# A change to a kernel

A Trainium2 kernel in raw Bass. Each change is traced through the code before it is run; then its result is given, and at the end why.

## The inputs

From the reference program:

~~~python
D_MODEL = 2048
BATCH = 1
SEQ = 256
DEPTH = 2
N_A_LAYERS = max(DEPTH // 2, 1)
N_B_LAYERS = DEPTH - N_A_LAYERS
SSM_EXPAND = 2
D_INNER = SSM_EXPAND * D_MODEL
SSM_HEAD_DIM = 64
SSM_HEADS = D_INNER // SSM_HEAD_DIM
SSM_GROUPS = 8
D_STATE = 128
D_CONV = 4
CHUNK = 128
GN = SSM_GROUPS * D_STATE
CONV_DIM = D_INNER + 2 * GN
D_IN_PROJ = D_INNER + CONV_DIM + SSM_HEADS
ATT_HEAD_DIM = 64
ATT_HEADS = D_MODEL // ATT_HEAD_DIM
KV_HEADS = 4
Q_PER_KV = ATT_HEADS // KV_HEADS
Q_WIDTH = ATT_HEADS * ATT_HEAD_DIM
KV_WIDTH = KV_HEADS * ATT_HEAD_DIM
WINDOW = 128
ROT_DIM = ATT_HEAD_DIM // 4
ROPE_THETA = 500000.0
ALPHA = (2.0 * DEPTH) ** 0.25
BETA = (8.0 * DEPTH) ** -0.25
EPS = 1e-5
DEPTH_2 = 1
N_MIXERS = 2
GRID_W = 64
NA_HEADS = 16
NA_HEAD_DIM = D_MODEL // NA_HEADS
WIN_H = 8
WIN_W = 16
ML_PROJ_FACTOR = 2
ML_INNER = ML_PROJ_FACTOR * D_MODEL
ML_HEADS = 4
ML_HEAD_DIM = ML_INNER // ML_HEADS
ML_QKV_BLOCK = 4
ML_CONV_K = 4
ML_CHUNK = 64
MLP_HIDDEN = 4 * D_MODEL
def setup_inputs(seed=0):
    out = dict(first_inputs(seed))
    for name, value in second_inputs(seed + 1).items():
        if name != "x":
            out[name + "_2"] = value
    return out
def setup_inputs(seed=0):
    import zlib
    import numpy as np
    out = dict(_drawn_inputs(seed))
    spreads = {}
    factors = {'a_conv_b': 5.252,
     'a_norm_w': 7.383,
     'kv_b': 8.0,
     'b_q_bias': 8.0,
     'b_sinks': 8.0,
     'norm_mix_2': 7.775,
     'norm_mlp_2': 9.415,
     'na_q_gain_2': 8.0,
     'na_k_gain_2': 8.0,
     'na_rel_bias_2': 2.903}
    for name, (base, spread) in spreads.items():
        noise = np.random.default_rng([zlib.crc32(name.encode()), seed]).standard_normal(out[name].shape)
        drawn = base * np.exp(spread * noise) if base else spread * noise
        out[name] = __import__('jax').numpy.asarray(drawn.astype(out[name].dtype))
    for name, factor in factors.items():
        out[name] = (out[name] * factor).astype(out[name].dtype)
    return out
~~~

## The kernel

This version passes the check below. Parts that the changes do not touch are left out, as marked.

~~~python
import numpy as np
import concourse.bass as bass
from concourse import mybir
from concourse.alu_op_type import AluOpType as ALU
from contextlib import ExitStack
F32 = mybir.dt.float32
F32R = mybir.dt.float32r
I32 = mybir.dt.int32
ACT = mybir.ActivationFunctionType
AX = mybir.AxisListType
P = 128
T = 256
# ... lines 13 to 18 left out
SPAN = 40
KEYS = 4 * SPAN
EDGE = 4 * (SPAN - 32)
MAGIC = 12582912.0
CST = {"ident": (0, 128), "causal": (128, 384), "swa": (512, 384), "invf": (896, 8)}
CST_N = 904
# ... lines 25 to 32 left out
    before = np.where(i[None, :] <= i[:, None], 0.0, NEG)
# ... lines 34 to 49 left out
def plan():
# ... lines 51 to 79 left out
    for half in range(2):
        woven(features("w1", 16 * half, "w_1"), features("w1", 16 * half + 1, "w_1"))
        for n in range(2, 16):
            slots.extend(features("w1", 16 * half + n, "w_1"))
        held_back(*[unit("w2", 4 * half + n, "w_2", 64 * half + 16 * n, 32, apart="end" if half and n == 3 else None) for n in range(4)])
    visits = []
    i = 0
    while i < len(slots):
# ... lines 88 to 99 left out
        elif units[u].apart == "start" and j == 0:
# ... lines 101 to 108 left out
        elif units[u].apart == "end" and j == n - NH:
# ... lines 110 to 113 left out
        elif j == n - 1:
# ... lines 115 to 119 left out
def marks(units, slots, visits):
    last = {}
    for v, (_, _, products) in enumerate(visits):
        for m, (i, k, t, p) in enumerate(products):
# ... lines 124 to 127 left out
    for n, at in enumerate(sorted(set(last.values()))):
        count[at] = n + 1
    for key, at in last.items():
# ... lines 131 to 143 left out
    def advance(orders, done, reach, limit=None):
# ... lines 145 to 159 left out
            high.append(("w", on["high"], None))
            on["high"] += 1
    for i in range(1, 4):
        advance(out[0], 0, i + 1)
    done = 0
    for orders, (i, limit, _) in zip(out, visits):
        done = min(i, done + 2)
        advance(orders, done, done + (NL if i > 3 else 5), limit)
    return out
UNITS, SLOTS, VISITS = plan()
MARK, USED, END, AT = marks(UNITS, SLOTS, VISITS)
FEED = feed(SLOTS, VISITS)
INDEX = {(x.stage, x.n): u for u, x in enumerate(UNITS)}
ORDER = [(g, n) for g in range(GROUPS) for n in ("B", "C", "x0", "x1", "x2", "x3", "z0", "z1", "z2", "z3")]
def ended(stage, n, half=1):
    return AT[INDEX[stage, n], half]
# ... lines 176 to 182 stand in the diff
TURNED = turned_tiles()
TURNED_AT = {(k, t): n + 1 for n, (ks, ts) in enumerate(TURNED) for k in ks for t in ts}
SEMS = ("act", "dve",
        "second", "high", "low", "weights", "x_high", "x_low",
        "par", "cst", "wd", "wd_high", "wd_low", "cwb",
        "ones", "dt_raw", "dt_in", "dt_e", "dt_al", "dt", "dt_t", "dt_tok", "da", "cum_ps", "cum_sb", "decs", "cum_out", "cum_in",
        "part", "sum", "ev", "conv", "tanh", "made", "cb_ps", "cb", "xc_ps", "xc", "dec", "mm", "y_ps", "ysum", "gated", "sq", "ssum", "ms", "rr", "rr_ps", "yn",
        "y_high", "y_low",
        "xres", "x1_out", "x1_in", "gb", "kvb", "res", "centred", "ln_ps", "ln_ev", "ln_high", "ln_low", "affine", "cols", "pos", "rope",
        "kv", "krows", "kt_ps", "kt", "qb0", "qb1", "qadd", "roped", "qt_ps", "qt", "sc_ps", "sm", "es", "e_es", "ex", "pn", "pt_ps", "pt", "o_ps", "ot",
        "gpart", "gsum", "g_tanh", "g_z", "g_high", "g_low",
        "squares", "r1", "r2", "v2", "zeros", "bias0", "bias1", "hsq", "hr", "hn", "kq_ps", "kq_t", "s2_ps", "s2", "nm2", "ex2", "pn2", "p2_ps", "p2", "edges", "o2_ps",
        "o_high", "o_low", "x3r", "x3_out", "x3_in", "x3_ps", "x3_high", "x3_low",
        "hpart", "hsum", "hsqr", "h_high", "h_low", "w2r", "out")
class Waits:
    def __init__(self, eng, own=None):
        self.eng, self.mine, self.seen, self.told = eng, own, {}, 0
    def wait_ge(self, sem, n):
        if self.seen.get(sem.name, 0) < n:
            self.eng.wait_ge(sem, n)
            self.seen[sem.name] = n
    def own(self, instruction):
        instruction.then_inc(self.mine, 1)
        self.told += 1
        return self.told
# ... lines 208 to 210 left out
    def at(self, visit, steps):
        self.work.append([visit, steps])
# ... lines 213 to 223 left out
def build(nc, a):
    ctx = ExitStack()
    with ctx:
        S = {name: ctx.enter_context(nc.semaphore("s_" + name)) for name in SEMS}
# ... lines 228 to 241 left out
        ps = ctx.enter_context(nc.psum_tensor("ps", [P, 8, 512], F32))
# ... lines 243 to 256 left out
        cst = keep("cst", [P, CST_N])
# ... lines 258 to 296 left out
        kt = Region(area.at, 4096)("kt", [P, 4, T])
# ... lines 298 to 305 left out
        ot = area("ot", [P, 16, T])
        qt = area("qt", [P, 2, 512])
        qT = area("qT", [P, 4, T])
        qb = area("qb", [P, 2, 512])
        sms = att("sms", [P, 8, 384])
        red = att("red", [P, 2, 5, 4, 2])
        pts = [att(f"pt{i}", [P, 384]) for i in range(2)] + [area(f"pt{i}", [P, 384]) for i in range(2, 4)]
        area = Region(REST, RESTN)
        bias = area("bias", [P, 2, 4, 2 * KEYS])
# ... lines 315 to 329 left out
        def C(name):
            o, n = CST[name]
            return cst[:, o:o + n]
# ... lines 333 to 337 left out
        ident = C("ident")
# ... lines 339 to 376 left out
        def halves(i):
            return [slice(0, 512), slice(512, 1024)] if i == 0 else [slice(0, 1024)]
        def high_at(i, k=1):
            return i + 2 if i or k else 1
        def in_reach(i):
            return sm2[:, i, :].rearrange("p (t z) -> p t z", t=2)
        def by_columns(z):
            return z.rearrange("p k (r c) -> p k c r", r=4)
        def in_columns(z):
            return z.rearrange("p k (c r) -> p k c r", r=4)
        def by_rows(z):
            return z.rearrange("p k (c r) -> p k r c", r=4)
        def in_rows(z):
            return z.rearrange("p k (r c) -> p k r c", r=4)
        def chunk(k):
# ... lines 392 to 401 stand in the diff
            both = ps[:, 6 + k % 4 // 2, :].rearrange("p (k t) -> p k t", k=2)
            hi, lo = (z[:, k:k + 2, :] for z in (ohi, olo))
            return both, hi, lo
        def sync_program(eng):
            w = Waits(eng)
            side = Side()
            def fetch(kind, i, n):
                if kind == "x":
                    k = slice(i, i + n)
                    eng.dma_start(xraw[:, k, :], a["xt"][:, k, :]).then_inc(s_x[chunk(i)], 16)
                    return
                c = halves(i)[n or 0]
                if i >= NL:
                    w.wait_ge(S["weights"], USED[i - NL])
                u, j = SLOTS[i]
# ... lines 417 to 425 left out
            for v, orders in enumerate(FEED):
                for order in orders[0]:
                    fetch(*order)
                if v == 4:
                    eng.dma_start(par[:, :], a["par"]).then_inc(S["par"], 16)
                    eng.dma_start(cst[:, :], a["cst"]).then_inc(S["cst"], 16)
# ... lines 432 to 435 left out
        def gpsimd_program(eng):
# ... lines 437 to 449 left out
            for n, name in enumerate(("ln_g", "ln_b")):
# ... lines 451 to 457 left out
            w.wait_ge(S["affine"], 8)
# ... lines 459 to 465 left out
            w.wait_ge(S["ot"], 8)
            for n, name in enumerate(("ln_g", "ln_b")):
# ... lines 468 to 470 left out
            for n in range(4):
                if n > 1:
                    w.wait_ge(S["s2"], 4 * (n - 2) + 4)
                eng.dma_start(bias[:, n % 2, :, :].rearrange("p h k -> p (h k)"), a["bias"][n, :, :]).then_inc(S[f"bias{n % 2}"], 16)
# ... lines 475 to 483 left out
        def scalar_program(eng):
# ... lines 485 to 487 left out
            def act(func, out, x, **kw):
                return eng.activation(out, x, func, **kw)
            def copy(out, x, **kw):
                return eng.activation(out, x, ACT.Copy, **kw)
            def high(kind, i, n):
                if kind == "x":
                    k = slice(i, i + n)
                    w.wait_ge(s_x[chunk(i)], 16)
                    copy(xhi[:, k, :], xraw[:, k, :]).then_inc(S["x_high"], 1)
# ... lines 497 to 501 left out
                copy(whi[:, i % NH, c], raw[:, i % NL, c]).then_inc(S["high"], 1)
            def time_steps():
                w.wait_ge(S["wd"], 16)
                copy(wdhl[:, :, 0, :], wd[:, :, :]).then_inc(S["wd_high"], 1)
# ... lines 506 to 510 left out
                act(ACT.Exp, e1, e1, scale=-1.0).then_inc(S["dt_e"], 1)
                w.wait_ge(S["par"], 16)
                act(ACT.Exp, al, R("alog", rows=64)).then_inc(S["dt_al"], 1)
            def copy_others(u, out, columns=False, rows=False):
# ... lines 515 to 517 left out
                if columns:
                    return copy(in_columns(out), by_columns(others))
                if rows:
                    return copy(in_rows(out), by_rows(others))
                return copy(out, others)
            def in_proj(n):
# ... lines 524 to 529 left out
                for b, (g, x) in enumerate(blocks_of[n]):
                    if x[0] == "z":
                        w.wait_ge(S["gated"], 4 * (g - 1) + int(x[1]) + 1)
                        copy(place(g, x), sums[:, n % 2, b, :], scale=0.5).then_inc(S["ev"], 1)
# ... lines 534 to 540 left out
                    act(ACT.Identity, place(g, x), sums[:, n % 2, b, :], bias=shift, scale=t[3]).then_inc(S["ev"], 1)
                yield 3
                for b, x in enumerate(blocks_of[n]):
# ... lines 544 to 547 left out
                    else:
                        act(ACT.Tanh, th[:, b, :], sums[:, n % 2, b, :], scale=0.5).then_inc(S["tanh"], 1)
            def scan(g):
                for h in range(8):
# ... lines 552 to 557 left out
                    for t in range(2):
                        q = own(act(ACT.Relu, arg[:, h % 2, t * P:t * P + P], c[:, t * P:t * P + P], bias=decs[:, t, H:H + 1], scale=-1.0))
                    w.wait_ge(S["mm"], H - 1)
                    act(ACT.Exp, dec[:, h % 2, P:T], c[:, P:T], bias=decs[:, 2, H:H + 1])
                    w.wait_ge(mine, q)
                    act(ACT.Exp, dec[:, h % 2, :].rearrange("p (b q) -> p b q", b=3)[:, 0:3:2, :],
                        arg[:, h % 2, :].rearrange("p (b q) -> p b q", b=2), scale=-1.0).then_inc(S["dec"], 1)
# ... lines 565 to 572 left out
                for j in range(4):
                    w.wait_ge(S["yn"], 4 * g + j + 1)
                    copy(yhi[:, 4 * g + j, :], y2[:, j, :]).then_inc(S["y_high"], 1)
            def turned(layer, n):
                at = 11 * layer + n
                ks, tiles = TURNED[n]
                width = P * len(tiles)
                buf, bank = lnt[:, at % 4, :], ps[:, 4 + at % 4, :]
                if layer == 0:
                    w.wait_ge(S["par"], 16)
                else:
                    w.wait_ge(S["cols"], 2)
                w.wait_ge(S["ln_low"], at - 3)
                w.wait_ge(S["ln_ps"], at + 1)
                for j, k in enumerate(ks):
                    scale, shift = (R("g0", k), R("b0", k)) if layer == 0 else (gm[:, k:k + 1], bm[:, k:k + 1])
                    last = act(ACT.Identity, buf[:, j * width:j * width + width], bank[:, j * width:j * width + width], scale=scale, bias=shift)
                last.then_inc(S["ln_ev"], 1)
                w.wait_ge(S["ln_ev"], at + 1)
                copy(xhi[:, ks[0]:ks[-1] + 1, tiles[0] * P:tiles[-1] * P + P],
                     buf[:, 0:width * len(ks)].rearrange("p (k t) -> p k t", k=len(ks))).then_inc(S["ln_high"], 1)
            def square(c):
                for t in range(2):
                    m = 2 * c + t
                    w.wait_ge(S["squares"], m)
                    act(ACT.Square, junk[:, :], res[:, t, 512 * (c % 4):512 * (c % 4) + 512], accum_out=sqs[:, t, c % 4:c % 4 + 1]).then_inc(S["squares"], 1)
            def layer_norm(layer):
                yield 4
                for n in range(3):
                    turned(layer, n)
                yield 3
                for n in (3, 5, 7, 9):
                    turned(layer, n)
                    turned(layer, n + 1)
                    yield 2
                if layer == 1:
                    yield 2
                    for c in range(4):
                        w.wait_ge(S["affine"], 8 + 2 * c + 2)
                        square(c)
                        yield
            def keys():
                yield 7
                for half in range(2):
                    w.wait_ge(S["kt_ps"], half + 1)
# ... lines 618 to 646 stand in the diff
                yield
                w.wait_ge(S["roped"], 5)
                w.wait_ge(S["g_low"], n - 1)
                copy_others(INDEX["gate", n], gate[:, n % 2, 0, :].rearrange("p (k t) -> p k t", k=2), columns=True).then_inc(S["gpart"], 1)
                yield 2
                w.wait_ge(S["gsum"], n + 1)
                act(ACT.Tanh, gate[:, n % 2, 1, :], gate[:, n % 2, 0, :], scale=0.5).then_inc(S["g_tanh"], 1)
                yield 2
                w.wait_ge(S["g_z"], n + 1)
                copy(ghi[:, 2 * n:2 * n + 2, :], gate[:, n % 2, 0, :].rearrange("p (k t) -> p k t", k=2)).then_inc(S["g_high"], 1)
            def values(n):
                u = INDEX["v2", n]
                w.wait_ge(S["r1"], 1)
                for t in range(2):
                    w.wait_ge(S["weights"], END[u, t])
                    act(ACT.Identity, v2[:, t, 512 * n:512 * n + 512], ps[:, banks(u)[t], :], scale=r1[:, t:t + 1]).then_inc(S["v2"], 1)
                yield
            def head_norm(m):
# ... lines 665 to 667 left out
                for t in range(2):
                    for h in range(4):
# ... lines 670 to 672 left out
                        act(ACT.Square, junk[:, 0:P], ps[:, banks(u)[t], h * P:h * P + P], accum_out=hs[:, c:c + 1]).then_inc(S["hsq"], 1)
# ... lines 674 to 676 left out
                for t in range(2):
                    for h in range(4):
                        c = 4 * t + h
                        act(ACT.Identity, kq[:, m % 2, t, h * P:h * P + P], ps[:, banks(u)[t], h * P:h * P + P], scale=hr[:, c:c + 1]).then_inc(S["hn"], 1)
                    yield 1 if t == 0 else 3
                w.wait_ge(S["s2_ps"], 4 * (m // 2))
                for half in range(2):
                    w.wait_ge(S["kq_ps"], 2 * m + half + 1)
                    o = ps[:, 4 + half, :]
                    if m % 2 == 0:
                        w.wait_ge(S["r1"], 3)
                        act(ACT.Identity, kT2[:, 2 * half:2 * half + 2, :], o.rearrange("p (j t) -> p j t", j=2), scale=gqk).then_inc(S["kq_t"], 1)
                    else:
                        copy(qT2[:, 2 * half:2 * half + 2, :], o.rearrange("p (j t) -> p j t", j=2)).then_inc(S["kq_t"], 1)
            def near(n):
                nm, ss, rd = (red2[:, n % 2, i, :] for i in range(3))
                yield 13
                w.wait_ge(S["nm2"], n + 1)
                for h in range(4):
                    x = in_reach((4 * n + h) % 5)
                    for t in range(2):
                        c = 2 * h + t
                        act(ACT.Exp, x[:, t], x[:, t], bias=nm[:, c:c + 1], accum_out=ss[:, c:c + 1]).then_inc(S["ex2"], 1)
                    if h == 1:
                        yield
                def turned_to(pr):
                    w.wait_ge(S["zeros"], 1)
                    w.wait_ge(S["o2_ps"], 4 * (n - 1) + 2 * pr + 2)
                    w.wait_ge(S["p2_ps"], 2 * n + pr + 1)
                    o = pt2[:, 2 * pr:2 * pr + 2, :]
                    x = ps[:, 4 + pr, :].rearrange("p (m k q) -> p m k q", m=2, k=2)
                    copy(o[:, :, 0:P], x[:, :, 0, :])
                    copy(o[:, :, 2 * KEYS - P:2 * KEYS], x[:, :, 1, :]).then_inc(S["p2"], 1)
                def part(m):
# ... lines 711 to 713 left out
                    copy(hi, both).then_inc(S["o_high"], 1)
# ... lines 715 to 722 left out
            def into_x(n):
                yield 3
                for half in range(2):
                    w.wait_ge(S["x3_ps"], 2 * n + half + 1)
                    for i in range(2):
                        k = 4 * n + 2 * half + i
                        act(ACT.Identity, xhi[:, k, :], ps[:, 4 + (2 * n + half) % 4, i * T:i * T + T], scale=R("mlp", k)).then_inc(S["x3_high"], 1)
# ... lines 730 to 733 left out
            def hidden(U):
                yield
                w.wait_ge(S["h_low"], U - 3)
                copy_others(INDEX["w1", U], rl[:, U % 4, :].rearrange("p (k t) -> p k t", k=2), rows=True).then_inc(S["hpart"], 1)
                yield 2
                if U >= 16:
                    w.wait_ge(S["weights"], END[INDEX["w2", 3], 1])
                k = 2 * (U % 16)
                w.wait_ge(S["hsqr"], U + 1)
                copy(hhi[:, k:k + 2, :], rl[:, U % 4, :].rearrange("p (k t) -> p k t", k=2)).then_inc(S["h_high"], 1)
            side.at(8, time_steps())
            for n in range(40):
                side.at(ended("in", n), in_proj(n))
            for g in range(GROUPS):
                side.at(scan_at(g) + 2, scan(g))
# ... lines 749 to 755 stand in the diff
                side.at(ended("gate", n), gates(n))
            side.at(ended("bo", 3, 0), layer_norm(1))
            for n in range(4):
                side.at(values_at(n), values(n))
            for n in range(4):
                side.at(ended("k2", n), head_norm(2 * n))
                side.at(ended("q2", n), head_norm(2 * n + 1))
                side.at(ended("q2", n), near(n))
            for n in range(4):
                side.at(ended("o", n), into_x(n))
            for U in range(32):
                side.at(ended("w1", U), hidden(U))
            for n in range(4):
                side.at(ended("w1", 4 + 2 * n) + 2, third_squares(n))
            for v, orders in enumerate(FEED):
# ... lines 771 to 774 left out
        def vector_program(eng):
# ... lines 776 to 778 left out
            def tt(op, out, x, y):
                return eng.tensor_tensor(out, x, y, op)
# ... lines 781 to 808 left out
            def time_steps():
# ... lines 810 to 812 left out
                x, e1, mx, d, s, s2, p, dt, ct = d64
# ... lines 814 to 819 left out
                ts(mx, x, 0.0, ALU.max)
# ... lines 821 to 841 left out
                stt(dt, p, 2.0, ALU.mult, mx, ALU.add).then_inc(S["dt"], 1)
# ... lines 843 to 857 left out
            def rope_tables():
                ang, k, kh, kl, r, h2, sn, cn = (rope_t[:, i, :] for i in range(8))
                w.wait_ge(S["pos"], 16)
                w.wait_ge(S["cst"], 16)
                q = own(eng.tensor_copy(posf, pos))
                w.wait_ge(mine, q)
                q = own(tt(ALU.mult, by_tok(ang), posf.unsqueeze(2).to_broadcast([P, 2, 8]), C("invf").unsqueeze(1).to_broadcast([P, 2, 8])))
# ... lines 865 to 934 left out
            def in_proj(n):
# ... lines 936 to 955 left out
                for b, x in enumerate(blocks_of[n]):
# ... lines 957 to 960 left out
            def scan(g):
                X = xs[g % 2]
                yield
                w.wait_ge(S["cst"], 16)
                w.wait_ge(S["cb_ps"], g + 1)
                w.wait_ge(S["mm"], 8 * g)
                tt(ALU.mult, cb[:, :], ps[:, 4, 0:384], C("causal")).then_inc(S["cb"], 1)
# ... lines 968 to 985 left out
                for j in range(4):
                    stt(y2[:, j, :], X[:, j, :], R("d", 4 * g + j), ALU.mult, ps[:, 4 + j // 2, (j % 2) * T:(j % 2) * T + T], ALU.add).then_inc(S["ysum"], 1)
# ... lines 988 to 1069 left out
            def layer_norm(layer):
# ... lines 1071 to 1096 left out
                for c in range(4):
# ... lines 1098 to 1104 left out
                    for t in range(2):
                        w.wait_ge(mine, qs[t])
                        tt(ALU.add, res[:, t, r], res[:, t, r], lngb[:, 1, r]).then_inc(S["affine"], 1)
                    yield
            def mean_square(part):
                w.wait_ge(S["squares"], part)
                q = own(eng.tensor_reduce(rms, sqs, AX.X, ALU.add))
# ... lines 1112 to 1142 left out
                yield
                w.wait_ge(S["kv"], 4)
                rope(krows[:, :, :, 0:64], 4)
                w.wait_ge(S["roped"], 1)
                eng.tensor_copy(krows[:, :, :, 64:128], krows[:, :, :, 0:64]).then_inc(S["krows"], 1)
            def queries(g):
                u = INDEX["q", g]
                yield
                w.wait_ge(S[f"qb{g % 2}"], 16 * (g // 2 + 1))
                w.wait_ge(S["qt_ps"], 2 * g)
                for t in range(2):
                    w.wait_ge(S["weights"], END[u, t])
                    tt(ALU.add, qt[:, t, :], ps[:, banks(u)[t], :], qb[:, g % 2, :]).then_inc(S["qadd"], 1)
                yield
                w.wait_ge(S["qadd"], 2 * g + 2)
                rope(qt[:, :, :].rearrange("p t (h d) -> p t h d", h=8), 8)
# ... lines 1159 to 1176 stand in the diff
                q = own(ts(nm, nm, -1.0, ALU.mult))
                w.wait_ge(mine, q)
                tt(ALU.add, es, sinks, nm).then_inc(S["es"], 1)
                yield 2
                for pr in range(2):
                    c = slice(2 * pr, 2 * pr + 2)
                    w.wait_ge(S["e_es"], Q + 1)
                    w.wait_ge(S["ex"], 8 * Q + 4 * pr + 4)
                    q = own(tt(ALU.add, rd[:, c, :], ss[:, c, :], es[:, c, :]))
                    w.wait_ge(mine, q)
                    q = own(eng.reciprocal(rd[:, c, :], rd[:, c, :]))
                    w.wait_ge(mine, q)
                    for i in (2 * pr, 2 * pr + 1):
# ... lines 1190 to 1196 stand in the diff
                w.wait_ge(S["gpart"], n + 1)
                add_parts(INDEX["gate", n], gz.rearrange("p (k t) -> p k t", k=2), columns=True).then_inc(S["gsum"], 1)
                yield 2
                w.wait_ge(S["gsum"], n + 1)
                w.wait_ge(S["g_tanh"], n + 1)
                q = own(stt(gz, gate[:, n % 2, 1, :], 1.0, ALU.add, gz, ALU.mult))
                w.wait_ge(mine, q)
                w.wait_ge(S["ot"], n + 1)
                stt(gz, gz, 0.5, ALU.mult, ot[:, k:k + 2, :].rearrange("p k t -> p (k t)"), ALU.mult).then_inc(S["g_z"], 1)
                yield 2
                w.wait_ge(S["g_high"], n + 1)
                tt(ALU.subtract, glo[:, k:k + 2, :], gz.rearrange("p (k t) -> p k t", k=2), ghi[:, k:k + 2, :].bitcast(F32)).then_inc(S["g_low"], 1)
            def second_norm_columns():
                mix = par[:, 304:320]
                w.wait_ge(S["par"], 16)
                tt(ALU.mult, gm, par[:, 372:388], mix).then_inc(S["cols"], 1)
                tt(ALU.mult, bm, par[:, 388:404], mix).then_inc(S["cols"], 1)
                yield
# ... lines 1215 to 1230 left out
            def near(n):
                nm, ss, rd = (red2[:, n % 2, i, :] for i in range(3))
                yield 11
                for h in range(4):
                    H = 4 * n + h
                    w.wait_ge(S[f"bias{n % 2}"], 16 * (n // 2 + 1))
# ... lines 1237 to 1239 left out
                    tt(ALU.add, sm2[:, H % 5, :], ps[:, 4 + h, 0:2 * KEYS], bias[:, n % 2, h, :]).then_inc(S["s2"], 1)
                    w.wait_ge(S["s2"], H + 1)
                    q = own(eng.tensor_reduce(nm[:, 2 * h:2 * h + 2], in_reach(H % 5), AX.X, ALU.max))
# ... lines 1243 to 1245 left out
                ts(nm, nm, -1.0, ALU.mult).then_inc(S["nm2"], 1)
                yield 3
                w.wait_ge(S["ex2"], 8 * n + 8)
                q = own(eng.reciprocal(rd, ss))
# ... lines 1250 to 1270 left out
            def into_x(n):
# ... lines 1272 to 1274 left out
                for t in range(2):
                    w.wait_ge(S["affine"], 8 + 2 * n + t + 1)
# ... lines 1277 to 1280 left out
                for half in range(2):
                    for i in range(2):
                        k = 4 * n + 2 * half + i
                        w.wait_ge(S["x3_high"], 4 * n + 2 * half + 2)
                        stt(xlo[:, k, :], ps[:, 4 + (2 * n + half) % 4, i * T:i * T + T], R("mlp", k), ALU.mult,
# ... lines 1286 to 1307 left out
                    w.wait_ge(S["weights"], END[u, t])
                    stt(res[:, t, c], ps[:, banks(u)[t], :], r2[:, t:t + 1], ALU.mult, res[:, t, c], ALU.add).then_inc(S["w2r"], 1)
                yield
            scaled = {}
            side.at(9, time_steps())
            side.at(19, rope_tables())
            for n in range(40):
                side.at(ended("in", n), in_proj(n))
            for g in range(GROUPS):
                side.at(scan_at(g), scan(g))
            for layer, stage in enumerate(("ao", "bo")):
                for n in range(3):
                    side.at(ended(stage, n), add_done(layer, n))
                side.at(ended(stage, 3, 0), layer_norm_first(layer))
                side.at(ended(stage, 3), layer_norm(layer))
# ... lines 1323 to 1333 stand in the diff
                side.at(ended("q2", n), head_norm(2 * n + 1))
                side.at(ended("q2", n), near(n))
            for n in range(4):
                side.at(ended("o", n), into_x(n))
            side.at(ended("w1", 11), scale_of_x3())
            for U in range(32):
                side.at(ended("w1", U), hidden(U))
            for n in range(8):
                if n < 7:
                    side.at(ended("w2", n), out_of(n, 0, 1))
                else:
                    for t in range(2):
                        side.at(ended("w2", n, t), out_of(n, t))
            for v, orders in enumerate(FEED):
                for order in orders[2]:
# ... lines 1349 to 1354 left out
        def tensor_program(eng):
            w = Waits(eng)
            side = Side()
            def mul(out, x, y, start=True, stop=True):
                return eng.matmul(out, x, y, start=start, stop=stop, skip_group_check=True)
            def flip(out, x):
                return eng.transpose(out, x, ident if x.shape[0] == P else cst[0:x.shape[0], 0:x.shape[0]])
            def wait_for_banks(u):
# ... lines 1363 to 1368 left out
                elif x.stage in ("ao", "bo"):
                    w.wait_ge(S["res"], 8 * (x.stage == "bo") + 2 * n + 2)
                elif x.stage == "kv":
                    w.wait_ge(S["kv"], 4)
                elif x.stage == "q":
                    w.wait_ge(S["qadd"], 2 * n + 2)
                elif x.stage == "gate":
                    w.wait_ge(S["gsum"], n + 1)
                elif x.stage == "v2":
                    w.wait_ge(S["v2"], 2 * n + 2)
                elif x.stage in ("k2", "q2"):
                    w.wait_ge(S["hn"], 16 * n + 8 + 8 * (x.stage == "q2"))
                elif x.stage == "o":
                    w.wait_ge(S["x3r"], 2 * n + 2)
                elif x.stage == "w1":
# ... lines 1384 to 1415 left out
            def product(v, m, i, k, x, p):
# ... lines 1417 to 1422 left out
                if unit.feat:
                    left = weight(i, k, p == 2)[:, x * P:x * P + P]
                    bank = ps[:, banks(u)[x], :]
                    if p == 3:
                        factor(unit, k, (0, 1), 0)
                        factor(unit, k, (0, 1), 1)
                        q = mul(bank, left, xhl[:, k, :, :].rearrange("p s t -> p (s t)"), start=k == 0, stop=False)
                    else:
                        right = factor(unit, k, (0, 1), p == 1)[:, k, :]
                        q = mul(bank[:, 0:T] if p == 0 else bank[:, T:2 * T], left, right, start=k == 0 and p == 0, stop=last)
                else:
                    left = factor(unit, k, (x,), p == 2)
                    right = weight(i, k, p == 1)
                    q = mul(ps[:, banks(u)[x], :], left[:, k, x * P:x * P + P], right, start=(u, x) not in opened, stop=last)
# ... lines 1437 to 1439 left out
            def time_steps():
                w.wait_ge(S["wd_low"], 1)
                w.wait_ge(S["x_low"], 5)
                for k in range(16):
                    mul(ps[:, 7, 0:T], wdhl[:, k, :, :].rearrange("p s h -> p (s h)"), xhi[:, k, :], start=k == 0, stop=False)
                    q = mul(ps[0:64, 7, 0:T], wdhl[:, k, 0, :], xlo[:, k, :], start=False, stop=k == 15)
# ... lines 1446 to 1448 left out
                w.wait_ge(S["cst"], 16)
                w.wait_ge(S["dt_raw"], 2)
                w.wait_ge(S["dt"], 2)
                for t in range(2):
                    flip(ps[:, 7, t * 64:t * 64 + 64], dt[:, t * P:t * P + P])
                flip(ps[:, 7, P:P + 64], acol[:, :]).then_inc(S["dt_t"], 1)
                yield 2
                tri = cst[:, 128:256]
                w.wait_ge(S["da"], 1)
                w.wait_ge(S["ones"], 1)
                for t in range(2):
                    mul(ps[0:64, 7, t * P:t * P + P], da_tok[:, t, :], tri)
                    mul(ps[:, 7, T + t * 64:T + t * 64 + 64], tri, da_tok[:, t, :])
                mul(ps[:, 7, T + 128:T + 192], ones[:, :], da_tok[:, 0, :]).then_inc(S["cum_ps"], 1)
            def scan(g):
                Bm, Cm, X = bc[g % 2][:, 0, :], bc[g % 2][:, 1, :], xs[g % 2]
                w.wait_ge(S["made"], made_at(g, "C"))
                w.wait_ge(S["ysum"], 4 * (g - 1) + 2)
                mul(ps[:, 4, 0:T], Bm[:, 0:P], Cm)
                mul(ps[:, 4, T:384], Bm[:, P:T], Cm[:, P:T]).then_inc(S["cb_ps"], 1)
                for t in range(2):
# ... lines 1470 to 1473 left out
                    for j in range(4):
                        w.wait_ge(S["made"], made_at(g, f"x{j}"))
                        q = flip(ps[:, 5 + t, j * P:j * P + P], X[:, j, t * P:t * P + P])
                    q.then_inc(S["xc_ps"], 1)
                yield 12
                for j in range(4):
# ... lines 1480 to 1483 left out
                    for i in range(2):
                        h = 2 * j + i
                        w.wait_ge(S["mm"], 8 * g + h + 1)
                        mul(ps[64 * i:64 * i + 64, 4 + j // 2, c:c + T], xc[:, 0, 64 * h:64 * h + 64], cum[:, h, 0:T], stop=False)
                    for i in range(2):
                        h = 2 * j + i
                        q = mul(ps[64 * i:64 * i + 64, 4 + j // 2, c + P:c + T], xc[:, 1, 64 * h:64 * h + 64], cum[:, h, T:384], start=False)
# ... lines 1491 to 1495 left out
                for t in range(2):
                    q = mul(ps[:, 7, T + t:T + t + 1], ssum[:, t * P:t * P + P], ones[:, 0:1])
# ... lines 1498 to 1500 left out
                for t in range(2):
                    q = flip(ps[:, 7, t * P:t * P + P], rr[:, t:t + 1].to_broadcast([P, P]))
                q.then_inc(S["rr_ps"], 1)
            centred_at = (1, 1, 2, 4, 4, 5, 5, 6, 6, 8, 8)
            def turned(layer, n):
                at = 11 * layer + n
                ks, tiles = TURNED[n]
                width = P * len(tiles)
                w.wait_ge(S["cst"], 16)
                w.wait_ge(S["ln_ev"], at - 3)
                w.wait_ge(S["centred"], 8 * layer + centred_at[n])
                for j, k in enumerate(ks):
                    for t in tiles:
                        c = j * width + (t - tiles[0]) * P
                        q = flip(ps[:, 4 + at % 4, c:c + P], res[:, t, k * P:k * P + P])
                q.then_inc(S["ln_ps"], 1)
            def layer_norm(layer):
                yield 4
                for n in range(3):
                    turned(layer, n)
                yield 3
                for n in (3, 5, 7, 9):
                    turned(layer, n)
                    turned(layer, n + 1)
                    yield 2
            def keys():
                yield 6
                w.wait_ge(S["ln_ev"], 11)
                w.wait_ge(S["krows"], 1)
                for half in range(2):
                    for i in range(2):
                        for t in range(2):
                            q = flip(ps[:, 4 + half, i * T + t * P:i * T + t * P + P], krows[:, t, 2 * half + i, :])
# ... lines 1534 to 1591 stand in the diff
                    q.then_inc(S["o_ps"], 1)
            def head_norm(m):
                n = m // 2
                yield 8
                w.wait_ge(S["hn"], 8 * m + 8)
                if m % 2 == 0:
                    w.wait_ge(S["s2"], 4 * (n - 1) + 2)
                elif n == 0:
                    w.wait_ge(S["kq_t"], 2)
                else:
                    w.wait_ge(S["p2"], 2 * n)
                for half in range(2):
                    for j in range(2):
                        for t in range(2):
                            q = flip(ps[:, 4 + half, j * T + t * P:j * T + t * P + P], kq[:, m % 2, t, (2 * half + j) * P:(2 * half + j) * P + P])
                    q.then_inc(S["kq_ps"], 1)
            def near(n):
                yield 10
                for h in range(4):
# ... lines 1611 to 1613 left out
                    for t in range(2):
                        q = mul(ps[:, 4 + h, t * KEYS:t * KEYS + KEYS], qT2[:, h, t * P:t * P + P], kT2[:, h, t * (T - KEYS):t * (T - KEYS) + KEYS])
# ... lines 1616 to 1619 left out
                for pr in range(2):
                    if n < 3:
                        w.wait_ge(S["kq_t"], 4 * n + 5 + pr)
                    else:
                        w.wait_ge(S["s2"], 4 * n + 2)
                    for m in (2 * pr, 2 * pr + 1):
                        H = 4 * n + m
                        w.wait_ge(S["pn2"], 2 * H + 2)
                        for t in range(2):
                            at = t * (KEYS + EDGE)
                            q = flip(ps[:, 4 + pr, (m % 2) * T + t * P:(m % 2) * T + t * P + P], sm2[:, H % 5, at:at + P])
                    q.then_inc(S["p2_ps"], 1)
                    yield
                for pr in range(2):
                    w.wait_ge(S["v2"], 2 * n + 2)
                    w.wait_ge(S["s2"], 4 * n + 3 + pr)
                    w.wait_ge(S["p2"], 2 * n + pr + 1)
                    for m in (2 * pr, 2 * pr + 1):
                        H = 4 * n + m
                        w.wait_ge(S["edges"], H + 1)
                        o = ps[:, 6 + pr, (m % 2) * T:(m % 2) * T + T]
                        mul(o[:, 0:KEYS], v2[:, 0, H * P:H * P + P], pt2[:, m, 0:KEYS], stop=False)
                        q = mul(o[:, T - KEYS:T], v2[:, 1, H * P:H * P + P], pt2[:, m, KEYS:2 * KEYS], start=False)
                        q.then_inc(S["o2_ps"], 1)
                    yield
            def into_x(n):
                yield 3
                w.wait_ge(S["x3r"], 2 * n + 2)
                for half in range(2):
                    w.wait_ge(S["x3_low"], 2 * (2 * n + half) - 6)
                    for i in range(2):
                        k = 4 * n + 2 * half + i
                        for t in range(2):
                            q = flip(ps[:, 4 + (2 * n + half) % 4, i * T + t * P:i * T + t * P + P], res[:, t, k * P:k * P + P])
                    q.then_inc(S["x3_ps"], 1)
            side.at(11, time_steps())
            for g in range(GROUPS):
                side.at(scan_at(g), scan(g))
# ... lines 1658 to 1664 stand in the diff
            for n in range(4):
                side.at(ended("k2", n), head_norm(2 * n))
                side.at(ended("q2", n), head_norm(2 * n + 1))
                side.at(ended("q2", n), near(n))
            for n in range(4):
                side.at(ended("o", n), into_x(n))
            for v, (_, _, products) in enumerate(VISITS):
                for m, (i, k, x, p) in enumerate(products):
                    product(v, m, i, k, x, p)
                side.turn(v)
            side.rest(len(VISITS) - 1)
        block = ctx.enter_context(nc.Block())
        @block.sync
        def _(eng):
            sync_program(eng)
# ... lines 1680 to 1700 left out
def lay_out(x, positions, ln_g, ln_b, a_w_in, a_conv_w, a_conv_b, a_dt_bias, a_log, a_d, a_norm_w, a_w_out, kv_w, kv_b, b_w_in, b_q_bias, b_sinks, b_w_out,
# ... lines 1702 to 1714 left out
    d["cst"] = constants()
# ... lines 1716 to 1751 left out
    d["bias"] = neighbours(np.asarray(na_rel_bias_2)[0])
    return d
def neighbours(rel):
    col = np.arange(64)
    start = np.clip(col - 8, 0, 48)
    half, c, row, key_c, key_row = np.meshgrid(np.arange(2), np.arange(32), np.arange(4), np.arange(SPAN), np.arange(4), indexing="ij")
    c, key_c = c + 32 * half, key_c + 24 * half
# ... lines 1759 to 1773 left out
~~~

## The check

Each version is built for the chip and then run in the instruction-level simulator with its race detector on. The run must end, and the outputs must be finite and agree with the reference within bounds. A version can fail by a data race, a semaphore race, a deadlock, NaN or inf, wrong values, a read of memory that it has not written, or a refusal by the build. The simulator fills memory that was never written with NaN and refuses most reads of bytes that still belong to an earlier tile.

## Change 1, to the kernel above

~~~diff
--- before.py
+++ after.py
@@ -176,7 +176,7 @@
 def scan_at(g):
     return ended("in", ORDER.index((g, "x3")) // 2) + (8 if g else 11)
 def quad_at(Q):
-    return ended("q", 0) + 6 + 4 * Q
+    return ended("q", 0) + 6 + 5 * Q
 def turned_tiles():
     return [((0, 1), (0,)), ((2, 3), (0,)), ((4, 5, 6, 7), (0,)), ((0, 1), (1,)), ((2, 3), (1,)), ((4, 5), (1,)), ((6, 7), (1,)),
             ((8, 9), (0, 1)), ((10, 11), (0, 1)), ((12, 13), (0, 1)), ((14, 15), (0, 1))]
@@ -392,10 +392,8 @@
             return 1 + k // 4 if k else 0
         def quad_spans():
             return (0, slice(0, P)), (1, slice(P, 384))
-        def score_bank(Q, i):
-            return (6 + Q % 2, 5)[i % 2]
-        def quad_bank(Q, i):
-            return (6 + Q % 2, 5, 4, 6 + (Q + 1) % 2)[i]
+        def quad_bank(i):
+            return 4 + i
         def values_at(n):
             return ended("v2", n) + 1 if n else ended("bo", 3) + 18
         def parts_of_o(k):
@@ -618,29 +616,30 @@
                     copy(kt[:, 2 * half:2 * half + 2, :], ps[:, 4 + half, :].rearrange("p (h t) -> p h t", h=2)).then_inc(S["kt"], 1)
                     yield
             def queries(g):
-                yield 5
                 w.wait_ge(S["sc_ps"], 8 * g)
-                for half, bank in enumerate((7, 5)):
+                for half in range(2):
                     w.wait_ge(S["qt_ps"], 2 * g + half + 1)
-                    copy(qT[:, 2 * half:2 * half + 2, :], ps[:, bank, :].rearrange("p (j t) -> p j t", j=2), scale=0.125).then_inc(S["qt"], 1)
+                    copy(qT[:, 2 * half:2 * half + 2, :], ps[:, 4 + half, :].rearrange("p (j t) -> p j t", j=2), scale=0.125).then_inc(S["qt"], 1)
+                yield
             def quad(Q):
                 mx, nm, es, ss, rd = (red[:, Q % 2, i, :, :] for i in range(5))
-                yield 3
+                yield 4
                 w.wait_ge(S["es"], Q + 1)
                 act(ACT.Exp, es, es).then_inc(S["e_es"], 1)
-                for pr in range(2):
-                    for i in (2 * pr, 2 * pr + 1):
-                        for t, r in quad_spans():
-                            x = sms[:, (4 * Q + i) % 8, r]
-                            act(ACT.Exp, x, x, bias=nm[:, i, t:t + 1], accum_out=ss[:, i, t:t + 1]).then_inc(S["ex"], 1)
-                    yield 1 if pr == 0 else 4
+                for i in range(4):
+                    for t, r in quad_spans():
+                        x = sms[:, (4 * Q + i) % 8, r]
+                        act(ACT.Exp, x, x, bias=nm[:, i, t:t + 1], accum_out=ss[:, i, t:t + 1]).then_inc(S["ex"], 1)
+                    if i in (1, 2):
+                        yield
+                yield 2
                 for pr in range(2):
                     for i in (2 * pr, 2 * pr + 1):
                         H = 4 * Q + i
                         w.wait_ge(S["o_ps"], 2 * (Q - 1) + pr + 1)
                         w.wait_ge(S["pt_ps"], H + 1)
-                        copy(pts[H % 4][:, :], ps[:, quad_bank(Q, i), 0:384]).then_inc(S["pt"], 1)
-                    yield 1 if pr == 0 else 2
+                        copy(pts[H % 4][:, :], ps[:, quad_bank(i), 0:384]).then_inc(S["pt"], 1)
+                    yield
                 w.wait_ge(S["o_ps"], 2 * Q + 2)
                 copy(in_columns(ot[:, 2 * Q:2 * Q + 2, :]), by_columns(ps[:, 4, :].rearrange("p (k t) -> p k t", k=2))).then_inc(S["ot"], 1)
             def gates(n):
@@ -749,7 +748,7 @@
             side.at(ended("ao", 3, 0), layer_norm(0))
             side.at(ended("kv", 0), keys())
             for g in range(4):
-                side.at(ended("q", g), queries(g))
+                side.at(quad_at(2 * g) - 1, queries(g))
             for Q in range(8):
                 side.at(quad_at(Q), quad(Q))
             for n in range(8):
@@ -1159,18 +1158,19 @@
             def quad(Q):
                 mx, nm, es, ss, rd = (red[:, Q % 2, i, :, :] for i in range(5))
                 sinks = kvb[:, 512 + 4 * Q:516 + 4 * Q].unsqueeze(2).to_broadcast([P, 4, 2])
-                for pr in range(2):
-                    yield
-                    for i in (2 * pr, 2 * pr + 1):
-                        H = 4 * Q + i
-                        w.wait_ge(S["cst"], 16)
-                        w.wait_ge(S["affine"], 8)
+                for i in range(4):
+                    if i != 1:
+                        yield
+                    H = 4 * Q + i
+                    w.wait_ge(S["cst"], 16)
+                    w.wait_ge(S["affine"], 8)
+                    if H > 7:
                         w.wait_ge(S["pt_ps"], H - 7)
-                        w.wait_ge(S["sc_ps"], H + 1)
-                        tt(ALU.add, sms[:, H % 8, :], ps[:, score_bank(Q, i), 0:384], C("swa")).then_inc(S["sm"], 1)
-                        w.wait_ge(S["sm"], H + 1)
-                        for t, r in quad_spans():
-                            q = own(eng.tensor_reduce(mx[:, i, t:t + 1], sms[:, H % 8, r], AX.X, ALU.max))
+                    w.wait_ge(S["sc_ps"], H + 1)
+                    tt(ALU.add, sms[:, H % 8, :], ps[:, quad_bank(i), 0:384], C("swa")).then_inc(S["sm"], 1)
+                    w.wait_ge(S["sm"], H + 1)
+                    for t, r in quad_spans():
+                        q = own(eng.tensor_reduce(mx[:, i, t:t + 1], sms[:, H % 8, r], AX.X, ALU.max))
                 w.wait_ge(mine, q)
                 q = own(tt(ALU.max, nm, mx, sinks))
                 w.wait_ge(mine, q)
@@ -1190,7 +1190,7 @@
                         for t, r in quad_spans():
                             x = sms[:, (4 * Q + i) % 8, r]
                             ts(x, x, rd[:, i, t:t + 1], ALU.mult).then_inc(S["pn"], 1)
-                    yield
+                    yield 2
             def gates(n):
                 k, gz = 2 * n, gate[:, n % 2, 0, :]
                 yield 2
@@ -1323,11 +1323,11 @@
             side.at(ended("kv", 0), keys())
             for g in range(4):
                 side.at(ended("q", g), queries(g))
-            for Q in reversed(range(8)):
+            for Q in range(8):
                 side.at(quad_at(Q), quad(Q))
             for n in range(8):
                 side.at(ended("gate", n), gates(n))
-            side.at(quad_at(7) + 12, second_norm_columns())
+            side.at(quad_at(7) + 5, second_norm_columns())
             side.at(ended("bo", 3) + 17, scale_of_x2())
             for n in range(4):
                 side.at(ended("k2", n), head_norm(2 * n))
@@ -1534,58 +1534,52 @@
                     q.then_inc(S["kt_ps"], 1)
                     yield
             def queries(g):
-                yield 4
                 w.wait_ge(S["roped"], g + 2)
                 if g == 0:
                     w.wait_ge(S["kt"], 2)
                 else:
-                    w.wait_ge(S["sm"], 8 * g)
-                for half, bank in enumerate((7, 5)):
+                    w.wait_ge(S["pt"], 8 * g - 6)
+                for half in range(2):
                     for j in range(2):
                         for t in range(2):
-                            q = flip(ps[:, bank, j * T + t * P:j * T + t * P + P], qt[:, t, (2 * half + j) * P:(2 * half + j) * P + P])
+                            q = flip(ps[:, 4 + half, j * T + t * P:j * T + t * P + P], qt[:, t, (2 * half + j) * P:(2 * half + j) * P + P])
                     q.then_inc(S["qt_ps"], 1)
+                yield
             def quad(Q):
                 g = Q // 2
                 w.wait_ge(S["kt"], 2)
                 w.wait_ge(S["qt"], 2 * g + 2)
+                if Q == 1:
+                    w.wait_ge(S["sm"], 4)
+                elif Q:
+                    w.wait_ge(S["pt"], 4 * Q - 4)
+                    w.wait_ge(S["ot"], Q - 1)
                 for pr in range(2):
-                    if pr == 0:
-                        w.wait_ge(S["pt"], 4 * (Q - 2) + 2)
-                        w.wait_ge(S["sm"], 4 * Q)
-                    else:
-                        w.wait_ge(S["sm"], 4 * Q + 2)
                     h = 2 * (Q % 2) + pr
                     for t, n in ((0, P), (1, T)):
                         for i in range(2):
                             r = slice(64 * i, 64 * i + 64)
-                            q = mul(ps[:, score_bank(Q, i), t * P:t * P + n], qT[r, h, t * P:t * P + P], kt[r, g, 0:n])
+                            q = mul(ps[:, quad_bank(2 * pr + i), t * P:t * P + n], qT[r, h, t * P:t * P + P], kt[r, g, 0:n])
                             if t == 1:
                                 q.then_inc(S["sc_ps"], 1)
-                    yield 1 if pr == 0 else 4
-                def turned(i):
+                yield 7
+                if Q == 7:
+                    w.wait_ge(S["ot"], 7)
+                for i in range(4):
                     H = 4 * Q + i
-                    w.wait_ge(S["pn"], 2 * H + 2)
+                    w.wait_ge(S["pn"], 8 * Q + 4 + 4 * (i // 2))
+                    w.wait_ge(S["sm"], min(H + 5, 32))
                     for j in range(3):
-                        q = flip(ps[:, quad_bank(Q, i), j * P:j * P + P], sms[:, H % 8, j * P:j * P + P])
+                        q = flip(ps[:, quad_bank(i), j * P:j * P + P], sms[:, H % 8, j * P:j * P + P])
                     q.then_inc(S["pt_ps"], 1)
-                w.wait_ge(S["pt"], 4 * Q)
-                turned(0)
-                yield 2
-                w.wait_ge(S["sm"], min(4 * Q + 8, 32))
+                    if i % 2:
+                        yield
                 if Q % 2 == 0 and Q < 6:
                     w.wait_ge(S["qt"], Q + 4)
-                turned(1)
-                yield
-                w.wait_ge(S["ot"], Q)
-                turned(2)
-                turned(3)
-                yield 2
                 for pr in range(2):
-                    w.wait_ge(S["pt"], 4 * Q + 3)
+                    w.wait_ge(S["pt"], 4 * Q + 4)
                     for i in (2 * pr, 2 * pr + 1):
                         H = 4 * Q + i
-                        w.wait_ge(S["pt"], H + 1)
                         o = ps[64 * (i % 2):64 * (i % 2) + 64, 4, pr * T:pr * T + T]
                         mul(o, vt[:, 0, g * 64:g * 64 + 64], pts[H % 4][:, 0:T], stop=False)
                         q = mul(o[:, P:T], vt[:, 1, g * 64:g * 64 + 64], pts[H % 4][:, T:384], start=False)
@@ -1658,7 +1652,7 @@
             side.at(ended("ao", 3, 0), layer_norm(0))
             side.at(ended("kv", 0), keys())
             for g in range(4):
-                side.at(ended("q", g), queries(g))
+                side.at(quad_at(2 * g) - 2, queries(g))
             for Q in range(8):
                 side.at(quad_at(Q), quad(Q))
             side.at(ended("bo", 3, 0), layer_norm(1))
~~~

### Trace

1. Hunks in order.
- `quad_at`: quad spacing goes from 4 to 5 visits.
- Bank helpers: `score_bank` is dropped and `quad_bank(i)` = 4+i, so head i owns one bank.
- Scalar `queries`/`quad`: q is copied from banks 4, 5; yields change; P copies leave bank 4+i.
- Scalar schedule: `queries(g)` moves to `quad_at(2 * g) - 1`.
- Vector `quad`: new yields, bank 4+i, `pt_ps` wait only for H > 7.
- Vector tail: `yield 2` between the `pn` pairs.
- Vector schedule: forward registration, `second_norm_columns` at `quad_at(7) + 5`.
- Tensor `queries`/`quad`: banks 4, 5 and 4..7, with new waits on `pt`, `sm`, `ot`.
- Tensor schedule: `queries(g)` at `quad_at(2 * g) - 2`.

2. Offsets from v = quad_at(Q).
- Tensor: scores at +0, turns 0,1 at +7, turns 2,3 at +8, products with vt at +9.
- Vector: heads 0,1 at +1, head 2 at +2, head 3 and `es` at +3, `pn` pairs at +5 and +7.
- Scalar: Exp of heads 0,1 at +4, 2 at +5, 3 at +6, `pt` pairs at +8 and +9, `ot` at +10.
- Quad Q+1 starts at +5, so two quads share banks 4..7.

3. Do scores of Q overwrite live bytes? At Q=0, `qt` >= 2 frees banks 4, 5, and `keys` earlier waited `ln_ev` >= 11, so the turned tiles in banks 6, 7 have been read. At Q=1, `sm` >= 4 frees quad 0's scores. At Q=4, `pt` >= 12 covers all P copies through quad 2 and `ot` >= 3 covers its output in bank 4. Quad 3's scores were read before quad 2's turns passed `sm` >= 13..16, earlier on the same queue. At Q=7, `pt` >= 24 and `ot` >= 6 do the same. Closed by those waits.

4. Do turns overwrite unread scores of Q+1? Head i of quad Q waits `S["sm"], min(H + 5, 32)`. For Q=0, i=0 that is 5, exactly quad 1's head 0 in bank 4. For Q=3, i=3, H=15, it is 20, quad 4's head 3. For Q=7 it is 32. Bank 4 could also hold the previous quad's output. Scores of Q+1 already waited `ot` >= Q. Quad 7 has no successor, and `w.wait_ge(S["ot"], 7)` fills that gap. Closed.

5. Queries for g >= 1 go into banks 4, 5 at quad_at(2g)-2, which is +8 of quad 2g-2. The wait is `pt` >= 8g-6. For g=1 that is 2, so quad 0's heads 0,1 are copied out. Quad 1's scores in those banks were read, since turns 0,1 waited `sm` 5 and 6. For g=3 it is 18, quad 4's first pair. The visit's other side work touches banks 6, 7, so either order is safe. The products at +9 write bank 4 and even Q < 6 waits `qt` >= Q+4: Q=0 gives 4, the count after `queries(1)`. Q=4 gives 8, the final count. Closed.

6. Do the output products meet another reader? `pt` >= 4Q+4 means all four P banks are copied. Each head writes 64 partitions of bank 4, and `start=False` follows only on `o[:, P:T]`, whose bits its own first matmul set. The Trainium skill's PSUM page puts zero regions per bank and quadrant; the two heads use different quadrants, and the pr=1 clear meets a finished pr=0 group. Scalar reads bank 4 only after `o_ps` >= 2Q+2. Closed.

7. Row tiles: scores take `qT[r]` at partitions 0 and 64, two row tiles. The Trainium skill's PSUM page forbids them one bank together. `quad_bank(2 * pr + i)` gives banks 4/5, then 6/7, distinct for i=0 and 1. Width 384 fp32 fits 2 KiB. Closed.

8. SBUF reuse. `sms[H % 8]`: H=8 waits `pt_ps` >= 1, the turn of head 0; H=31 waits 24, the turn of head 23. For H <= 7 the removed wait had a target of at most 0. `pts[H % 4]`: quad Q waits `o_ps` >= 2(Q-1)+pr+1, the previous reader pair. `qT`: scalar waits `sc_ps` >= 8g, all scores of quads 0..2g-1. `qt`: vector waits `qt_ps` >= 2g before rewriting. `red[Q % 2]`: vector waited for the Exps of Q-2 before its own `pn`. No unguarded reuse.

9. Does in-order issue deadlock within quads? Vector +1 needs tensor +0. Scalar +4 needs vector +3. Vector +5 needs `ex` 8Q+4 from scalar +4; vector +7 needs 8Q+8 from scalar +6. Tensor +7 needs `pn` 8Q+4 from vector +5 and `sm` of Q+1's heads 0,1 from vector +6. Tensor +8 needs `pn` 8Q+8 from +7 and Q+1's head 3 from vector +8, whose inputs come from tensor +5. Scalar +8 and +9 need tensor +7 and +8. Tensor +9 needs scalar +9. Scalar +10 needs tensor +9. Tensor scores of Q+1 at +5 need `ot` Q, which is scalar's +10 of Q-1, also visit +5, fed by tensor +4. For queries: tensor +8 needs scalar +8, scalar +9 needs tensor +8, tensor +9 needs scalar +9. No loop.

10. Does the later schedule collide with the q units? Let e = ended("q", 0). Vector `queries(g)` at ended(q,g)+1 waits `qt_ps` >= 2g, issued by tensor at e+10g-6: e+4, e+14, e+24 for g=1,2,3. The old tensor order required ended(q,g) <= e+2+8g. The plan is left out, so exact ends are not visible. If the units are eight visits apart, as the old pitch of two quads at 4 suggests, vector asks at e+9, e+17, e+25, each after its supplier. A much tighter plan would block vector before the quad work that tensor needs. Open, with a small margin at g=3.

11. Gates: vector's `ot` >= n+1 sits at ended(gate,n)+4, and vector must have passed quad n's last `pn` at e+13+5n, e+48 for n=7. Scalar gates wait `roped` >= 5, the last `queries`, which indicates that gates come after all q units. With q ending at e+24 and four visits per gate, gate 7 asks at about e+60. It fits, though the plan is left out.

12. `second_norm_columns`: the old visit was e+6+28+12 = e+46, the new is e+6+35+5 = e+46. It now falls before quad 7 ends on vector. It writes `gm`, `bm`, whose placement is left out; nothing printed places them over attention buffers. Layer 1's turned tiles reach bank 4 only after `centred` >= 9, which descends from the bo products fed by the gates and so from `ot` 8. Closed as far as printed.

13. Weighing: every bank handover has a wait with the right count, including the end cases Q=1, Q=7 and `min(..., 32)`. The riskiest new access is quad Q's turn into a bank holding quad Q+1's scores, closed by `w.wait_ge(S["sm"], min(H + 5, 32))`. The remaining risk is a deadlock from visit positions in the unseen plan. The forecast is a pass.

Verdict before the run: it passes the check (chance of passing: 86 in 100).

### Result

The version passed the check. It also gave the right result on a Trainium2 chip.

## Why change 1 passed

A near version failed with a data race:

~~~text
PsumBankConflict: PSUM bank conflict (core 0): PE WRITE(ps) and the earlier Activation READ(ps) both use PSUM bank 4, partitions 0-31, and nothing orders them: the earlier instruction is Activation instruction #981 and engine PE is only synchronized with Activation instructions through #977.
Prior Instruction I-3739 : ACT Activation wait:S[s_o_ps]>=14 out=[dt.float32@ot_102_set+3072:[[4096, 128], [1, 512]]] in=[dt.float32@ps_set+2048:[[4096, 128], [256, 2], [1, 64], [64, 4]], 0, 1, 0] func=ActivationFunctionType.Copy  update:S[s_ot]++1
[cut]
~~~

From that version to this one:

~~~diff
--- before.py
+++ after.py
@@ -1564,4 +1564,6 @@
                                 q.then_inc(S["sc_ps"], 1)
                 yield 7
+                if Q == 7:
+                    w.wait_ge(S["ot"], 7)
                 for i in range(4):
                     H = 4 * Q + i
~~~

The easiest place to break is bank 4 at the end of the quad chain. Tensor order there is scores of quad 7, turns of quad 6, products of quad 6, turns of quad 7.

For Q from 1 to 6, the turn of head 0 follows the scores of quad Q+1. Those scores waited `S["ot"]` >= Q, so quad Q-1's output has left bank 4. Quad 7 has no successor, and its own scores waited only `ot` >= 6, which covers quads 0 to 5. `min(H + 5, 32)` watches vector reads of scores, not this scalar copy.

The line that holds is `w.wait_ge(S["ot"], 7)` under `if Q == 7`. The near version lacks it. In its message, the Activation read waits `s_o_ps` >= 14, which is 2Q+2 for Q = 6. It writes `ot` at 3072, or 12 × 256, so it is quad 6's output copy from bank 4. The PE writer is cut from the message; it is likely quad 7's head 0 `flip` into `quad_bank(0)`. The deciding rule is the message's: nothing orders the two uses of one bank. The Trainium skill's PSUM page likewise calls such overlap a collision.

The trace in hindsight. The forecast was right. Step 4 decided it: it named "`w.wait_ge(S["ot"], 7)` fills that gap", the exact line the near version lacks, although step 13 ranked the `sm` wait as riskiest. The offsets of step 2, the counts in steps 3 to 5 and 8, and the visits e+4, e+14, e+24, e+46 and e+48 recount correctly. Step 10 rested on a guessed eight-visit spacing of the q units, step 11 on guessed gate visits, and step 12 on the omitted placement of `gm` and `bm`. The pass settles that these lead to no deadlock or reported race in this version, and the chip run gave the right result; it does not confirm the guessed spacings.

To carry over. When overlapping iterations share PSUM banks and a bank's release is inherited from the next iteration's waits, check the last iteration separately: it has no successor and needs an order of its own after the bank's last reader, here a wait on the previous output's copy.
